# A change to a kernel

A Trainium2 kernel in raw Bass. Each change is traced through the code before it is run; then its result is given, and at the end why.

## The inputs

From the reference program:

~~~python
D_MODEL = 1024
BATCH = 1
SEQ = 512
DEPTH = 2
MLA_HEADS = 4
QK_NOPE_DIM = 128
QK_ROPE_DIM = 64
QK_HEAD_DIM = QK_NOPE_DIM + QK_ROPE_DIM
V_HEAD_DIM = 128
Q_LORA_RANK = 256
KV_LORA_RANK = 128
ROPE_THETA = 10000.0
SB_HEADS = 4
SB_HEAD_DIM = 128
D_FF = 2816
CONV_WIDTH = 3
BLOCK_Q = 128
SUB = 16
N_SUB = BLOCK_Q // SUB
EPS = 1e-6
N_MOD = 6
MLA_WIDTH = MLA_HEADS * V_HEAD_DIM
SB_WIDTH = SB_HEADS * SB_HEAD_DIM
IN_SPLITS = (Q_LORA_RANK, KV_LORA_RANK, QK_ROPE_DIM, SB_WIDTH, SB_WIDTH, SB_WIDTH, D_MODEL, D_MODEL)
D_IN = sum(IN_SPLITS)
IN_SPLIT_POINTS = [sum(IN_SPLITS[:i + 1]) for i in range(len(IN_SPLITS) - 1)]
CTX_LEN = 256
GRID_W = 64
N_MIXERS = 2
N_HEADS = 16
N_KV_HEADS = 4
HEAD_DIM = D_MODEL // N_HEADS
KV_GROUP = N_HEADS // N_KV_HEADS
ROPE_PAIRS_PER_AXIS = HEAD_DIM // 4
Q_BLOCK = 128
CONV_WIDTH_2 = 31
CONV_PAD = CONV_WIDTH_2 // 2
D_FF_2 = (((8 * D_MODEL + 2) // 3 + 255) // 256) * 256
N_CONV_LAYERS = (DEPTH + N_MIXERS - 1) // N_MIXERS
def setup_inputs(seed=0):
    out = dict(first_inputs(seed))
    for name, value in second_inputs(seed + 1).items():
        if name != "x":
            out[name + "_2"] = value
    return out
def setup_inputs(seed=0):
    import zlib
    import numpy as np
    out = dict(_drawn_inputs(seed))
    spreads = {}
    factors = {'g_norm1': 8.0,
     'b_in': 6.863,
     'g_q_lat': 8.0,
     'g_kv_lat': 8.0,
     'g_q_head': 8.0,
     'g_k_head': 8.0,
     'g_norm2': 6.708,
     'b_conv': 6.88,
     'conv_b_pw1_2': 64.0,
     'conv_b_dw_2': 200.0,
     'conv_ln_g_2': 23.632,
     'conv_ln_b_2': 64.0,
     'conv_b_pw2_2': 64.0,
     'attn_q_g_2': 64.0,
     'attn_k_g_2': 64.0,
     'ctx_2': 4.085,
     'c_ctx_2': 4.177,
     'b_mod_2': 8.0,
     'norm_g_2': 6.834,
     'conv_w_pw1_2': 2.775,
     'conv_w_dw_2': 2.767,
     'attn_wq_2': 2.731,
     'attn_wk_2': 2.722}
    for name, (base, spread) in spreads.items():
        noise = np.random.default_rng([zlib.crc32(name.encode()), seed]).standard_normal(out[name].shape)
        drawn = base * np.exp(spread * noise) if base else spread * noise
        out[name] = __import__('jax').numpy.asarray(drawn.astype(out[name].dtype))
    for name, factor in factors.items():
        out[name] = (out[name] * factor).astype(out[name].dtype)
    return out
~~~

## The kernel

This version passes the check below. Parts that the changes do not touch are left out, as marked.

~~~python
import math
import numpy as np
import concourse.bass as bass
from concourse import mybir
ALU = mybir.AluOpType
ACT = mybir.ActivationFunctionType
AX = mybir.AxisListType
F32 = mybir.dt.float32
F32R = mybir.dt.float32r
I32 = mybir.dt.int32
P = 128
EPS = 1e-6
# ... lines 13 to 18 left out
        self.at = {}
# ... lines 20 to 22 left out
        self.squares, self.square_free = [], {}
        self.h_reader, self.h_before = [None], {}
        self.tmp_slot = {}
    def mark(self, name, *event, by=1):
        self.raised[name] = self.raised.get(name, 0) + by
        assert (name, event) not in self.at, (name, event)
        self.at[name, event] = self.raised[name]
        return self.sems[name], by
    def ready(self, name, *event):
        if self.known is None:
            return self.sems[name], self.at.get((name, event), 1)
        return self.sems[name], self.known[name, event]
def constants(theta, rope_half, seq, grid_w, pairs):
    i = np.arange(P)
    cols, at = [], {}
    def put(name, a):
        at[name] = (sum(c.shape[1] for c in cols), a.shape[1])
# ... lines 40 to 55 left out
    pair = (i % 64) // 2
    where = np.where((pair < pairs)[:, None], (t // grid_w)[None, :], (t % grid_w)[None, :]).astype(np.float32)
# ... lines 58 to 60 left out
def write(nc, a, out, tally):
    mark, ready = tally.mark, tally.ready
    _, SEQ, D = a["x"].shape
    CTX = a["ctx_2"].shape[1]
    DEPTH = a["w_in"].shape[0]
    KD = D // P
# ... lines 67 to 75 left out
    TAPS = a["conv_w_dw_2"].shape[1]
    QUADS = 4
    PAD = TAPS // 2
    CUTS = np.cumsum([0, 256, 128, 64, 512, 512, 512, D, D]).tolist()
    C_QL, C_KV, C_KR, C_Q, C_K, C_V, C_GM, C_GS, _ = CUTS
# ... lines 81 to 92 left out
    def vector(name, src, n, dup=False):
        row = vec_at[name] = sum(r[1] for r in vec_rows)
# ... lines 95 to 121 left out
    VEC = sum(r[1] for r in vec_rows)
    VT = -(-VEC // P)
    vcols = sb("vcols", [VEC])
    def vec(name, i=0, n=1):
        c = vec_at[name] + i
        return vcols[:, c:c + n]
    def const(name, lo=0, n=None):
        c, w = CST[name]
        return cst[:, c + lo:c + (w if n is None else lo + n)]
    KB = 1024
    small = sb("small", [48])
    tap_cols = sb("tap_cols", [4, QUADS, KD])
# ... lines 134 to 137 left out
    hl_base = nc.sbuf_base
# ... lines 139 to 144 left out
    SQ = [sb(f"sq{i}", [SEQ]) for i in range(2)]
# ... lines 146 to 159 left out
    def at(name, kb, shape, dt=F32):
        size = int(np.prod(shape)) * 4
        assert kb * KB + size <= 80 * KB, name
        return nc.alloc_sbuf_tensor_at(name, [P, *shape], dt, offset=int(base + kb * KB))
# ... lines 164 to 198 left out
    SPAN = SEQ + PAD + CTX
    C_AT = SEQ + PAD
    PE_FIRST = TAPS - 4 * QUADS
    def pe_from(j):
        return PE_FIRST
    JT = [nc.alloc_sbuf_tensor_at(f"both_tmp{i}", [P, SPAN], F32, offset=int(kc_base + 3136 * i)) for i in range(TM)]
    TMP = {**{("one", i): x for i, x in enumerate(TB)}, **{("both", i): x for i, x in enumerate(JT)}}
    SL = [nc.alloc_sbuf_tensor_at(f"both_gate{i}", [P, BOTH], F32, offset=int(tmp_base + 4 * BOTH * i)) for i in range(2)]
# ... lines 207 to 213 stand in the diff
    YB = at("YB", 24, [KD, BOTH])
    vt_c = [at(f"vt_c{i}", 16 + i, [CTX]) for i in range(2)]
    KT = (SEQ + CTX) // P
    q_parts = at("q_parts", 0, [2 * KD, SEQ], F32R)
    k_hi, k_lo = at("k_hi", 32, [KVH, SEQ + CTX], F32R), at("k_lo", 44, [KVH, SEQ + CTX], F32R)
    v_parts = at("v_parts", 56, [KT, KVH, 3, HD], F32R)
    heads_in = [at(f"heads_in{i}", 74 + 2 * i, [SEQ]) for i in range(3)] + [spare]
    p2 = [nc.alloc_sbuf_tensor_at(f"p2{i}", [P, SEQ + CTX], F32, offset=int(hl_base + 8 * KB + 3 * KB * i)) for i in range(2)]
# ... lines 222 to 236 left out
    PS = nc.alloc_psum_tensor("PS", [P, 8, 512], F32)
# ... lines 238 to 240 left out
    for row, n, src, dup in vec_rows:
        while n:
# ... lines 243 to 250 left out
            row, n = row + k, n - k
    for n in (["bank_full%d" % b for b in range(8)] + ["bank_free%d" % b for b in range(8)]
              + ["raw_in%d" % r for r in range(RAW)]
              + ["w0_in%d" % i for i in range(KD)] + SIGNALS):
        tally.sems[n] = nc.alloc_semaphore(n)
    bank_of, use_of, uses = tally.banks, {}, {}
    holder, turn_of = {}, {"work": 0}
    slabs, split_no, release = [], {}, {}
    def full(job):
        return ready("bank_full%d" % bank_of[job], *job)
    def free(job):
        return tally.sems["bank_free%d" % bank_of[job]], use_of[job]
    def fill(job):
        return mark("bank_full%d" % bank_of[job], *job)
    def empty(job):
        return tally.sems["bank_free%d" % bank_of[job]], 1
    def bank(job, n=SEQ):
        if n > SEQ:
            return banks2(job, n)
        return PS[:, bank_of[job], 0:n]
# ... lines 271 to 294 left out
    WARM = 8
    def by_pool(key):
        return key[0] in BLOCK_1_SLABS or key[0:2] == ("dn", 1)
    def low_ready(key):
        return ready("w_low_pool" if by_pool(key) else "w_low", key)
    block_cm = nc.Block()
    block = block_cm.__enter__()
# ... lines 302 to 308 stand in the diff
            if ring in ("work", "pair"):
                size = 2 if ring == "pair" else 1
                b = turn_of["work"]
                b += b % size
                b %= 6
                turn_of["work"] = (b + size) % 6
            else:
                b, size = {"stat": 6, "mod": 7}[ring], 1
            begin_at(job, b, size)
# ... lines 318 to 338 left out
        def gemm(job, w, xh, xl, n, cols=slice(0, P), start=True, stop=True, each=None):
# ... lines 340 to 346 left out
        def linear(job, key, src, n):
# ... lines 348 to 350 left out
            gemm(job, w, Hh, Hl, n).then_inc(*fill(job))
            release[key] = full(job)
            mods()
        def both(job, w, i, cols, x, c, first, last, streams="xc"):
# ... lines 355 to 359 left out
        def linear_both(job, src, c_tag, kind="split"):
# ... lines 361 to 366 left out
            mm.then_inc(*fill(job))
            release[job] = full(job)
        def linear_pair_both(tag, *two):
# ... lines 370 to 377 left out
            for s, t in (("x", tag), ("c", c_tag)):
                for i in range(KD):
                    pe.wait_ge(*ready("h_low", t, i))
                    for (job, _, _), w in zip(two, ws):
                        mm = both(job, w, i, slice(0, P), (Hh[:, i, :], Hl[:, i, :]), (hc[0][:, i, :], hc[1][:, i, :]),
                                  i == 0, i == KD - 1, s)
                        if s == "c" and i == KD - 1:
                            mm.then_inc(*fill(job))
                            release[job] = full(job)
        def linear_pair(tag, n, *two):
# ... lines 388 to 393 left out
            for i in range(KD):
                pe.wait_ge(*ready("h_low", tag, i))
                for (job, _, _), w in zip(two, ws):
                    mm = three(bank(job, n), w[0][:, i, :], w[1][:, i, :], Hh[:, i, 0:n], Hl[:, i, 0:n],
                               i == 0, i == KD - 1)
                    if i == KD - 1:
                        mm.then_inc(*fill(job))
# ... lines 401 to 403 left out
        def stat(job, parts, n, matrix="ones"):
            for ev, lo, hi, first, final in parts:
                if first:
                    begin(job, "stat" if stream(job) == "x" else "mod")
                pe.wait_ge(*ready("squares", ev))
# ... lines 409 to 412 left out
                if final:
                    mm.then_inc(*fill(job))
                    tally.square_free[ev] = lambda: full(job)
                else:
                    mm.then_inc(*mark("squares_used", ev))
                    tally.square_free[ev] = lambda ev=ev: ready("squares_used", ev)
        def token_stat(job, part, n, first, final):
            for t in range(n // P):
# ... lines 421 to 431 stand in the diff
                                      const("ident"))
                mm.then_inc(*fill(job))
            keep_warm(fill_in[1])
        def summed_stat(tag, c, n):
            job, ev = ("ss", tag), (tag, c)
            if c > 0:
                i = len(tally.squares) % 2
                tally.squares.append(ev)
                tally.square_free[ev] = lambda: ready("sums", ev)
            if c == KD - 1:
                begin(job, "stat" if stream(job) == "x" else "mod")
                pe.wait_ge(*ready("sums", (tag, c - 1)))
                token_stat(job, STATS[stream(job)][0], n, True, False)
# ... lines 445 to 450 stand in the diff
            else:
                stat(("ss", tag), [((tag, c), 0, P, c == 0, c == KD - 1)], n)
            if c == KD - 1 and tag in WARM_AFTER:
                keep_warm(WARM_AFTER[tag])
        def norm_stats(tag, c):
# ... lines 456 to 462 stand in the diff
            if holder.get(b):
                pe.wait_ge(*free(holder[b]))
            holder[b] = None
            for _ in range(count):
                pe.matmul(PS[:, b, :], const("ident"), cst[:, 0:512], start=True, stop=True)
# ... lines 468 to 486 left out
        def mod_total(block_of):
# ... lines 488 to 494 left out
            mm.then_inc(*fill(job))
# ... lines 496 to 503 left out
        def mod_turn(block_of):
            job = ("mod_t", *block_of)
            begin(job)
            pe.wait_ge(*free(("mod", *block_of)))
            for q in range(4):
                mm = pe.transpose(bank(job)[:, q * P:(q + 1) * P], mod_row[:, q * P:(q + 1) * P], const("ident"))
            mm.then_inc(*fill(job))
        def mods():
            pace[0] += 1
            if queue and pace[0] % pace[1] == 0:
                what, block_of, r = queue.pop(0)
                if what == "rows":
                    pe.wait_ge(*ready("mod_w_in", block_of, r))
                    mm = mod_rows(block_of, r, mod_w)
                    if r == KD - 1:
                        mm.then_inc(*fill(("mod", *block_of)))
# ... lines 520 to 532 left out
        def load_x(s):
            n = NS[s]
            for c in range(KD):
# ... lines 536 to 541 left out
                mm.then_inc(*fill(job))
        def to_tokens(job, src):
# ... lines 544 to 546 left out
            mm.then_inc(*fill(job))
        def last_turns(j):
            tag = ("post", ("ffn", 1, "x"))
            job, ev = ("ss", tag), (tag, j)
# ... lines 551 to 560 left out
            if j == KD - 1:
                begin(job, "stat")
                pe.wait_ge(*ready("sums", (tag, j - 1)))
                pe.wait_ge(*ready("squares", ev))
# ... lines 565 to 568 left out
                mm.then_inc(*fill(job))
# ... lines 570 to 582 left out
        def ffn_both():
            tag, w2 = ("f", 0, "x"), a["ffn_w2_2"][0]
            for lo, hi in F_GROUPS:
# ... lines 586 to 592 left out
                for j in range(KD):
# ... lines 594 to 604 left out
                    mm.then_inc(*fill(job))
# ... lines 606 to 610 left out
        def down(name, w_src, half, n, stat_tag, after=None):
            for j in range(KD):
# ... lines 613 to 624 left out
                mm.then_inc(*fill(job))
# ... lines 626 to 631 left out
            if half == 1 and stat_tag:
                norm_stat(stat_tag, KD - 1, n)
                token_rows(stat_tag)
        def conv_both():
            for j in range(KD):
                w = {x: a["conv_w_pw1_2"][0, :, c0 + j * P:c0 + (j + 1) * P] for x, c0 in (("a", 0), ("g", D))}
                if j == 0:
                    linear_pair_both(("n", 0, "x"), *((("pw1" + x, "x", j), w[x], "split") for x in "ag"))
                else:
# ... lines 641 to 660 stand in the diff
                if j > 1:
                    linear_both(("pw2", "x", j), pw2(j), ("ln", "c"))
# ... lines 663 to 682 stand in the diff
        def attention_inputs():
            tag, c_tag = ("n", 1, "x"), ("n", 1, "c")
            wk = lambda p: a["attn_wk_2"][0, :, p * P:(p + 1) * P]
            linear_pair_both(tag, *((("k2", "x", p), wk(p), "split") for p in range(2)))
            jobs = attention_jobs
# ... lines 688 to 703 left out
        def head_stat(one):
# ... lines 705 to 709 left out
            pe.matmul(bank(job), const("swap_pair"), head_in(one)[:, :], start=True, stop=True).then_inc(*fill(job))
        def ctx_key_stat(g):
            stat(("ss", "k2", "c", g), [(("k2", "c", g), 0, P, True, True)], CTX, "blocks")
        def values_turned(job, n):
# ... lines 714 to 719 left out
            mm.then_inc(*fill(("turned", *job)))
# ... lines 721 to 731 left out
        def up_latents(l):
# ... lines 733 to 735 left out
            for h in range(HEADS):
# ... lines 737 to 739 left out
                three(bank(job), w[0][:, 0, c], w[1][:, 0, c], kv_h[:, :], kv_l[:, :], True, True).then_inc(*fill(job))
            wv = [x[:, 0, :].rearrange("p (h two c) -> p h two c", h=HEADS, two=2)[:, :, 1, :] for x in w]
            for t in range(QT):
# ... lines 743 to 747 left out
                pe.matmul(o, kv_h[:, tile], wv[1], start=False, stop=True, skip_group_check=True)\
                  .then_inc(*fill(job))
            release[key] = full(job)
            W = NOPE + ROPE
            for pair in range(2):
# ... lines 753 to 759 left out
                for h in range(2):
                    job = ("qn", l, 2 * pair + h)
                    begin(job)
                    gemm(job, w, ql_h, ql_l, SEQ, slice(h * P, (h + 1) * P)).then_inc(*fill(job))
                job = ("qr", l, pair)
                begin(job)
                gemm(job, w, ql_h, ql_l, SEQ, slice(2 * P, 3 * P)).then_inc(*fill(job))
                release[key] = full(job)
        def stick_scores(l, h):
            for job, kbs in zip([("z", l, h, i) for i in range(3)], ((0,), (1, 3), (2,))):
# ... lines 770 to 778 left out
                mm.then_inc(*fill(job))
# ... lines 780 to 1029 left out
    def first_slab(tag):
        return {"n1": ("kv", tag[1]), "n2": ("up", tag[1], 0, 0), "f": ("up1", *tag[1:], 0), "ln": ("pw2", tag[1], 0),
                "n": (("pw1a", "k2")[tag[1]] if tag[0] == "n" else "", tag[-1], 0)}[tag[0]]
# ... lines 1033 to 1043 left out
    def _(dve):
# ... lines 1045 to 1050 left out
        sr, newton = {"x": None, "c": None}, {"x": None, "c": None}
        tmp_free, tmp_n = {}, {"one": 0, "both": 0}
        def after(inst, name, *event):
            inst.then_inc(*mark(name, *event))
            return tally.sems[name], tally.at[name, event]
        def own(inst):
            chain_n[0] += 1
            return after(inst, "dve_chain", chain_n[0])
        def ahead(key):
            for k, i in slabs_ahead(key, done):
                mod_work(done[0])
                if by_pool(k):
                    continue
                src, high = halves(slab_of[k], raw[number[k] % RAW], Wh[i])
                _, low = halves(slab_of[k], raw[number[k] % RAW], Wl[i])
                dve.wait_ge(*ready("w_high", k))
                dve.tensor_tensor(low, src, high.bitcast(F32), ALU.subtract).then_inc(*mark("w_low", k))
# ... lines 1068 to 1106 left out
        def tmp(event, ring="one"):
# ... lines 1108 to 1113 left out
        def rstd(job, n, count):
            s = stream(job)
            tag, by_token = job[1], job[1] in BY_TOKEN
            v, y, t, r = (TOKENS if by_token else STATS)[s]
            n = n // P if by_token else n
            sums_over[job] = count, newton[s]
            dve.wait_ge(*ready("stat_ln", job))
            if newton[s]:
                dve.wait_ge(*newton[s])
            dve.tensor_scalar(v[:, 0:n], bank(job, n), 1.0 / count, EPS, ALU.mult, ALU.add).then_inc(*empty(job))
            dve.wait_ge(*free(job))
            dve.wait_ge(*ready("stat_y", job))
            done_ = own(dve.tensor_tensor(t[:, 0:n], y[:, 0:n], y[:, 0:n], ALU.mult))
            dve.wait_ge(*done_)
            done_ = own(dve.scalar_tensor_tensor(t[:, 0:n], v[:, 0:n], -0.5, t[:, 0:n], ALU.mult, ALU.mult))
            dve.wait_ge(*done_)
            if sr[s] and not by_token:
                dve.wait_ge(*sr[s])
            root_ = dve.scalar_tensor_tensor(r[:, 0:n], t[:, 0:n], 1.5, y[:, 0:n], ALU.add, ALU.mult)
            done_ = after(root_, "stat_r", tag) if by_token else own(root_)
            dve.wait_ge(*done_)
            newton[s] = done_
        def sum_squares(tag, c):
            if 0 < c < KD - 1:
                s, ev = stream(("ss", tag)), (tag, c)
# ... lines 1139 to 1144 left out
        def scaled(o, x, g, n, rows=slice(0, P), s="x", r=None):
            return dve.scalar_tensor_tensor(o, x, g, STATS[s][3][rows, 0:n] if r is None else r, ALU.mult, ALU.mult)
        def norm_to_h(tag, n, g, sh, gains=None, ring="one"):
# ... lines 1148 to 1161 left out
            for c in range(KD):
                slot[c], o = tmp(("h", tag, c), ring)
                one = scaled(o[:, 0:n], XS[s][:, c, 0:n], g(c), n, s=s, r=bank(("r", tag), n) if by_token else None)
                if by_token:
                    one.then_inc(*(empty(("r", tag)) if c == KD - 1 else mark("h_pre", tag, c)))
# ... lines 1167 to 1171 left out
        def norms_to_h(kind, l, ring="both"):
# ... lines 1173 to 1194 left out
        def post_norm(tag, n, src, gg, ring="one"):
            s = tag[-1]
            row, prev = ("r", ("post", tag)), None
            dve.wait_ge(*full(row))
            x = XS[s]
            def add(c, i, t):
# ... lines 1201 to 1203 left out
            for c in range(KD):
# ... lines 1205 to 1208 left out
                else:
                    t.then_inc(*empty(row))
# ... lines 1211 to 1220 left out
        def conv_both():
# ... lines 1222 to 1226 left out
            def gate(j):
# ... lines 1228 to 1232 left out
                if j >= 2:
                    dve.wait_ge(*ready("shifted", j - 2, 3, 3))
                dve.scalar_tensor_tensor(u[:, PAD:PAD + SEQ], bank(a_), b, SL[j % 2][:, 0:SEQ], ALU.add, ALU.mult)
                dve.scalar_tensor_tensor(u[:, C_AT + PAD:C_AT + PAD + CTX], bank(a_, BOTH)[:, SEQ:], b, SL[j % 2][:, SEQ:],
                                         ALU.add, ALU.mult).then_inc(*empty(a_))
                dve.wait_ge(*free(a_))
            def add_pe_taps(j, own_taps):
                dve.wait_ge(*own_taps)
                dve.wait_ge(*full(("taps", j)))
                dve.tensor_tensor(CV[:, j, :], CV[:, j, :], bank(("taps", j), SPAN), ALU.add).then_inc(*empty(("taps", j)))
            gate(0)
            for j in range(KD):
# ... lines 1245 to 1249 left out
                for tap in range(2, pe_from(j)):
                    if tap == 5 and j > 0:
                        add_pe_taps(j - 1, own_taps)
                    if tap in (4, 8) and j + 1 < KD:
                        ahead(("pw1a" if tap == 4 else "pw1g", "x", j + 1))
                    dve.wait_ge(*t[tap % 2])
                    t[tap % 2] = own(dve.scalar_tensor_tensor(accs[tap % 2], u[:, tap:tap + SPAN], vec("w_dw", tap * KD + j),
                                                              accs[tap % 2], ALU.mult, ALU.add))
                dve.wait_ge(*t[0])
                dve.wait_ge(*t[1])
# ... lines 1260 to 1267 stand in the diff
                for c in range(KD):
                    ins = dve.scalar_tensor_tensor(CV[:, c, where[s]], bank(job, n), -1.0 / D, CV[:, c, where[s]],
                                                   ALU.mult, ALU.add)
                    ins.then_inc(*(empty(job) if c == KD - 1 else mark("centred", s, c)))
# ... lines 1272 to 1282 stand in the diff
            for j in range(KD):
                ahead(("pw2", "x", j))
                for s in ("x", "c"):
                    sum_squares(("post", ("conv", s)), j - 1)
            post_norms(("conv",), 0, 8)
        def post_norms(tag, l, what):
            for s in ("x", "c"):
                rstd(("ss", ("post", (*tag, s))), NS[s], D)
# ... lines 1291 to 1293 left out
        def ffn_both():
            norms_to_h("f", 0)
            for lo, hi in F_GROUPS:
                for f in range(lo, hi):
# ... lines 1298 to 1303 left out
                    dve.tensor_tensor(o[:, 0:BOTH], SL[f % 2][:, :], bank(u3, BOTH), ALU.mult).then_inc(*empty(u3))
                    dve.wait_ge(*ready("g_high", "both", f))
                    low_of(gb_l[:, f - lo, :], gb_h[:, f - lo, :], i, BOTH, "g_low", "both", f)
                for j in range(KD):
# ... lines 1308 to 1313 left out
                    if lo > 0:
                        dve.wait_ge(*full(job))
                        dve.wait_ge(*free(("dn_both", 0, j)))
                        dve.tensor_tensor(YB[:, j, :], YB[:, j, :], bank(job, BOTH), ALU.add).then_inc(*empty(job))
            post_norms(("ffn", 0), 0, 9)
        def ffn_2(l, s):
# ... lines 1320 to 1322 left out
            for half in range(2):
                for f in range(half * FH, (half + 1) * FH):
# ... lines 1325 to 1330 left out
                    dve.tensor_tensor(o[:, 0:n], sl[f % 2][:, 0:n], bank(u3, n), ALU.mult).then_inc(*empty(u3))
                    dve.wait_ge(*ready("g_high", *name, f))
                    low_of(g_l[:, f % FH, 0:n], g_h[:, f % FH, 0:n], i, n, "g_low", *name, f)
                for j in range(KD):
# ... lines 1335 to 1337 left out
                    if half == 1:
# ... lines 1339 to 1341 left out
                        dve.tensor_tensor(Y[:, j, 0:n], Y[:, j, 0:n], bank(job, n), ALU.add).then_inc(*empty(job))
# ... lines 1343 to 1345 left out
        def y_to_tokens(j):
            job = ("yt", j)
            dve.wait_ge(*full(job))
            dve.tensor_copy(YT[:, :, j * P:(j + 1) * P], bank(job).rearrange("p (t c) -> p t c", c=P)).then_inc(*empty(job))
        def last_norm():
# ... lines 1351 to 1354 left out
            dve.tensor_scalar(v, PS[:, bank_of[job], 0:QT], 1.0 / D, EPS, ALU.mult, ALU.add).then_inc(*empty(job))
# ... lines 1356 to 1369 left out
        def copy_tokens(job, n):
# ... lines 1371 to 1373 left out
            dve.tensor_copy(dst[:, :, c * P:(c + 1) * P], bank(job, n).rearrange("p (t c) -> p t c", c=P))\
               .then_inc(*empty(job))
        def rope(job, buf, n):
            dve.wait_ge(*full(job))
            i, o = tmp(("rope", job))
            dve.tensor_tensor(o[:, 0:n], bank(job, n), turnS[:, 0:n], ALU.mult).then_inc(*empty(job))
# ... lines 1380 to 1434 left out
        def vec_columns(tiles):
            for v0 in range(tiles[0], tiles[-1] + 1, 4):
                job = ("vec", v0)
                lo, hi = v0 * P, min(v0 + 4, tiles[-1] + 1) * P
                hi = min(hi, VEC)
# ... lines 1440 to 1503 left out
        for l in range(DEPTH):
# ... lines 1505 to 1641 left out
            for half in range(2):
                for f in range(half * FH, (half + 1) * FH):
                    ups = [("up", l, s, f) for s in range(2)]
                    tok = [None, None]
                    for tap in (1, 0):
                        for s in range(2):
# ... lines 1648 to 1652 left out
                            lag = 2 - tap
# ... lines 1654 to 1685 left out
        for n in range(len(tiles) + 10):
# ... lines 1687 to 1704 left out
            if 0 <= n - 5 < len(tiles):
# ... lines 1706 to 1710 left out
                if n % 2 == 0:
                    dve.wait_ge(*ready("pt2_high", "ctx", u))
                    dve.tensor_tensor(pt2_lo[u % 2][:, QT:, :], bank(("pt2_ctx", u)).rearrange("p (k c) -> p k c", k=KT - QT),
                                      pt2_hi[u % 2][:, QT:, :].bitcast(F32), ALU.subtract).then_inc(*empty(("pt2_ctx", u)))
# ... lines 1715 to 1726 left out
    def _(act):
# ... lines 1728 to 1731 left out
        def own(inst):
            chain_n[0] += 1
            inst.then_inc(*mark("act_chain", chain_n[0]))
            return tally.sems["act_chain"], chain_n[0]
        def ahead(key):
            for k, i in slabs_ahead(key, done):
                n = number[k]
                src, high = halves(slab_of[k], raw[n % RAW], Wh[i])
                act.wait_ge(*ready("raw_in%d" % (n % RAW), k))
                if done[0] >= WS:
                    act.wait_ge(*release[keys[done[0] - WS]])
                act.activation(high, src, ACT.Copy).then_inc(*mark("w_high", k))
        table_set = [None]
        def ln_and_exp():
            if table_set[0] != LN_AND_EXP:
                act.preload_act_table_set(LN_AND_EXP)
                table_set[0] = LN_AND_EXP
        def silu(o, src, **kw):
            table_set[0] = None
            return act.activation(o, src, ACT.Silu, **kw)
        def evict(job, o, n, func=ACT.Copy, bias=None, scale=1.0):
# ... lines 1753 to 1756 left out
            act.activation(o, bank(job, n), func, scale=scale, **kw).then_inc(*empty(job))
        def square(event, src, n, rows=slice(0, P), bias=0.0):
            if event[1] == KD - 2 and ("ss", event[0]) in sums_over:
                ln_and_exp()
            if event[0] in SUMMED and event[1] == 0:
# ... lines 1762 to 1764 left out
                act.activation(STATS[stream(job)][0][:, 0:n], src, ACT.Square, bias=bias).then_inc(*mark("squares", event))
# ... lines 1766 to 1768 left out
            if i >= 2:
                act.wait_ge(*tally.square_free[tally.squares[i - 2]]())
            act.activation(SQ[i % 2][rows, 0:n], src, ACT.Square, bias=bias).then_inc(*mark("squares", event))
# ... lines 1772 to 1790 left out
        def norm_to_h(tag, n, sh, between=None):
# ... lines 1792 to 1794 left out
            if tally.h_before.get(tag):
                act.wait_ge(*full(tally.h_before[tag]))
            if between:
                between()
            for c in range(KD):
                act.wait_ge(*(free(("r", tag)) if tag in BY_TOKEN and c == KD - 1 else ready("h_pre", tag, c)))
# ... lines 1801 to 1811 left out
        def conv_both():
            norms_to_h("n", 0, lambda c: free(("x_t", "c", c)))
            for j in range(KD):
                ahead(("pw1a", "x", j))
                ahead(("pw1g", "x", j))
# ... lines 1817 to 1834 stand in the diff
            for j in range(KD):
                job = ("pw2", "x", j)
                ahead(job)
                act.wait_ge(*full(job))
                for x, lo, hi in (("x", 0, SEQ), ("c", SEQ, BOTH)):
                    square((("post", ("conv", x)), j), bank(job, BOTH)[:, lo:hi], hi - lo, bias=vec("b_pw2", j))
                evict(job, YB[:, j, :], BOTH, ACT.Identity, vec("b_pw2", j))
# ... lines 1842 to 1846 left out
        def ffn_both():
            norms_to_h("f", 0, lambda c: ready("x_new", ("conv", "c"), c))
            for lo, hi in F_GROUPS:
                for f in range(lo, hi):
# ... lines 1851 to 1857 left out
                    if f == lo and lo > 0:
                        act.wait_ge(*full(("dn_both", F_GROUPS[F_GROUPS.index((lo, hi)) - 1][0], KD - 1)))
# ... lines 1860 to 1873 left out
        def ffn_2(l, s):
# ... lines 1875 to 1905 left out
            act.activation(y, PS[:, bank_of[job], 0:QT], ACT.Ln, scale=1.0 / D, bias=const("eps")).then_inc(*mark("stat_ln", job))
# ... lines 1907 to 2176 left out
    def _(pool):
        for i, (o, src) in enumerate(pieces[1]):
            pool.dma_start(o, src).then_inc(*mark("vec_in_rest", *([i] if i + 1 < len(pieces[1]) else []), by=16))
# ... lines 2180 to 2188 left out
        for g in range(4):
            for i in range(4):
                one = pool.tensor_copy(tap_cols[32 * i:32 * i + 32, g, :, :],
                                       w_dw[32 * g:32 * g + 32, PE_FIRST + i:PE_FIRST + i + 4 * QUADS - 3:4, :])
                one.then_inc(*mark("tap_cols", g, i))
                pool.wait_ge(*ready("tap_cols", g, i))
        pool.wait_ge(*full(("dn", 1, DEPTH - 1, "x", 1, KD - 1)))
        for j in range(KD):
            if j >= 2:
                pool.wait_ge(*full(("taps", j - 2)))
            w = tap_cols[:, :, :, j].rearrange("p g q -> p q g").unsqueeze(3).broadcast_to([P, QUADS, 4, 32])
            fold = const("fold").unsqueeze(1).unsqueeze(1).broadcast_to([P, QUADS, 4, 32])
            pool.tensor_tensor(WQ[j % 2][:, :, :, :], fold, w, ALU.mult).then_inc(*mark("tap_weights", j))
        def own(inst, *event):
            inst.then_inc(*mark("ctx_parts", *event))
            return ready("ctx_parts", *event)
        pool.wait_ge(*ready("x_new", ("ffn", 0, "x"), KD - 1))
# ... lines 2206 to 2229 left out
    def _(sp):
        def load_x(s):
            for t in range(NS[s] // P):
                last = t == NS[s] // P - 1
                sp.dma_start(xin[s][:, t, :], (a["x"] if s == "x" else a["ctx_2"])[0, t * P:(t + 1) * P, :])\
                  .then_inc(*mark("x_in", s, *([] if last else [t]), by=16))
        cv_in = lambda o, v: (o, v.rearrange("(p t) -> p t", t=KD))
        sp.dma_start(cst[:, :], cst_dram[:, :]).then_inc(*mark("const_in", by=16))
        loads = [cv_in(cvec[2][:, 0, :], a["c_2"][0]), cv_in(cvec[2][:, 1, :], a["c_ctx_2"]),
                 cv_in(cvec[1][:, 0, :], a["c"][0])]
        for i, (o, src) in enumerate(loads):
            sp.dma_start(o, src).then_inc(*mark("c_in", *([] if i == 2 else [i]), by=16))
        sp.dma_start(pos_i[:, :], a["positions"][0:1, :].broadcast_to([P, SEQ])).then_inc(*mark("pos_in", by=16))
        load_x("x")
        def load_slab(n, src, k, w, key):
            o = raw[n % RAW][:, 0:k * w].rearrange("p (k c) -> p k c", k=k)
            for lo, hi, piece in src:
                last = [] if hi == w else [lo]
                sp.dma_start(o[:, :, lo:hi], piece).then_inc(*mark("raw_in%d" % (n % RAW), key, *last, by=16))
        for r in range(KD):
            if r == KD - 1:
                for n, (key, src, k, w, _) in enumerate(slabs[0:2]):
                    load_slab(n, src, k, w, key)
            sp.dma_start(w0[r][:, :], a["w_ada"][0, :, 0:FIRST].rearrange("(p t) c -> p t c", t=KD)[:, r, :])\
# ... lines 2254 to 2267 stand in the diff
            while mod_units and n >= (before[2] + 5 if before else 4):
                block_of, r, _ = unit = mod_units.pop(0)
                if before:
                    if summed_mod(before[0]):
                        sp.wait_ge(*ready("mod_sum", *before[0:2]))
                    elif before[1] == KD - 1:
                        sp.wait_ge(*full(("mod", *before[0])))
                    else:
                        sp.wait_ge(*ready("mod_w_used", *before[0:2]))
# ... lines 2277 to 2279 left out
                sp.dma_start(mod_w[:, :], w_mod.rearrange("(p t) c -> p t c", t=KD)[:, r, :])\
                  .then_inc(*mark("mod_w_in", block_of, r, by=16))
            if key == ("up", DEPTH - 1, 1, 3):
                sp.wait_ge(*full(("wo", DEPTH - 1, KD - 1)))
                load_x("c")
            if key == ("up", DEPTH - 1, 0, 0):
                sp.wait_ge(*ready("rotated", ("swap", "q", DEPTH - 1, 1)))
                sp.dma_start(turnC[:, :], turn_dram[:, 0:SEQ]).then_inc(*mark("turn_in", 0, by=16))
                sp.dma_start(turnS[:, :], turn_dram[:, SEQ:2 * SEQ]).then_inc(*mark("turn_in", by=16))
# ... lines 2289 to 2291 left out
            if n >= RAW:
                sp.wait_ge(*low_ready(slabs[n - RAW][0]))
            if n >= 2:
                load_slab(n, src, k, w, key)
        for t in range(QT):
            sp.wait_ge(*ready("out_rows", t))
            sp.dma_start(out[0, t * P:(t + 1) * P, :], XT[:, t, :]).then_inc(*mark("stored", t, by=16))
        sp.wait_ge(*ready("stored", QT - 1))
    block_cm.__exit__(None, None, None)
# ... lines 2301 to 2307 stand in the diff
NAMES = ("x c positions w_ada b_ada g_norm1 w_in b_in g_q_lat w_uq g_kv_lat w_ukv g_q_head g_k_head w_branch_mla "
         "w_branch_sb w_out g_norm2 w_up w_conv b_conv w_down c_2 ctx_2 c_ctx_2 w_mod_2 b_mod_2 norm_g_2 "
         "conv_w_pw1_2 conv_b_pw1_2 conv_w_dw_2 conv_b_dw_2 conv_ln_g_2 conv_ln_b_2 conv_w_pw2_2 conv_b_pw2_2 "
         "attn_wq_2 attn_wk_2 attn_wv_2 attn_wo_2 attn_q_g_2 attn_k_g_2 ffn_w1_2 ffn_w3_2 ffn_w2_2").split()
def kernel(**inputs):
# ... lines 2313 to 2316 left out
    for _ in range(2):
# ... lines 2318 to 2321 left out
        tally = Tally(known)
# ... lines 2323 to 2326 left out
~~~

## The check

Each version is built for the chip and then run in the instruction-level simulator with its race detector on. The run must end, and the outputs must be finite and agree with the reference within bounds. A version can fail by a data race, a semaphore race, a deadlock, NaN or inf, wrong values, a read of memory that it has not written, or a refusal by the build. The simulator fills memory that was never written with NaN and refuses most reads of bytes that still belong to an earlier tile.

## Change 1, to the kernel above

~~~diff
--- before.py
+++ after.py
@@ -207,7 +207,7 @@
     U = [at(f"U{i}", 3.25 * i, [SPAN + 2 * PAD]) for i in range(2)]
     CV = at("CV", 6.5, [KD, SPAN])
     UQ_W = SPAN + 4 * (QUADS - 1)
-    UQ = at("UQ", 31, [4, UQ_W])
+    UQ = [at("UQ", 31, [4, UQ_W]), nc.alloc_sbuf_tensor_at("UQ_last", [P, 4, UQ_W], F32, offset=int(hl_base - 16 * KB))]
     WQ = [at(f"WQ{i}", 44 + 3 * i, [QUADS, 4, 32]) for i in range(2)]
     F_GROUPS = [(max(0, hi - 4), hi) for hi in range(FC - 4 * (FC // 4), FC + 1, 4) if hi > 0]
     gb_h, gb_l = at("gb_h", 0, [4, BOTH], F32R), at("gb_l", 12, [4, BOTH], F32R)
@@ -302,7 +302,7 @@
     NS = {"x": SEQ, "c": CTX}
     SUMMED = ([("n2", l) for l in range(DEPTH)] + [("n1", 1), ("n", 0, "x"), ("post", ("att", "x")), ("post", ("ffn", 1, "x"))]
               + [("post", (*y, x)) for y in (("conv",), ("ffn", 0)) for x in "xc"])
-    BY_TOKEN = [t for t in SUMMED if t != ("post", ("ffn", 1, "x"))]
+    BY_TOKEN = [t for t in SUMMED if t != ("post", ("ffn", 1, "x"))] + [("ln", s) for s in "xc"]
     @block.tensor
     def _(pe):
         def begin(job, ring="work"):
@@ -421,11 +421,12 @@
                 mm = pe.matmul(PS[:, bank_of[job], t:t + 1], part[:, t * P:(t + 1) * P], const("ones", 0, 1),
                                start=first and t == 0, stop=final, skip_group_check=True)
             return mm
-        def token_rows(*tags, fill_in=(1, 2)):
-            keep_warm(fill_in[0])
+        def token_rows(*tags, fill_in=(1, 2), rings=None):
+            if fill_in[0]:
+                keep_warm(fill_in[0])
             for tag in tags:
                 job, s = ("r", tag), stream(("ss", tag))
-                begin(job)
+                begin(job, rings[s] if rings else "work")
                 pe.wait_ge(*ready("stat_r", tag))
                 for t in range(NS[s] // P):
                     mm = pe.transpose(bank(job)[:, t * P:(t + 1) * P], TOKENS[s][3][:, t:t + 1].broadcast_to([P, P]),
@@ -445,6 +446,20 @@
                 pe.wait_ge(*ready("squares", ev))
                 token_stat(job, SQ[i], n, False, True).then_inc(*fill(job))
                 tally.square_free[ev] = lambda: full(job)
+        def chunk_stat(tag, c, n):
+            job, ev = ("ss", tag), (tag, c)
+            if c == 0:
+                begin(job)
+            i = len(tally.squares) % 2
+            tally.squares.append(ev)
+            pe.wait_ge(*ready("squares", ev))
+            mm = token_stat(job, SQ[i], n, c == 0, c == KD - 1)
+            if c == KD - 1:
+                mm.then_inc(*fill(job))
+                tally.square_free[ev] = lambda: full(job)
+            else:
+                mm.then_inc(*mark("squares_used", ev))
+                tally.square_free[ev] = lambda: ready("squares_used", ev)
         def norm_stat(tag, c, n):
             if tag in SUMMED:
                 summed_stat(tag, c, n)
@@ -456,7 +471,7 @@
             for s in ("x", "c"):
                 one = (tag[0], (*tag[1][:-1], s)) if tag[0] == "post" else (*tag[:-1], s)
                 norm_stat(one, c, NS[s])
-        WARM_AFTER = {("n1", 0): WARM, ("ln", "c"): 4, ("f", 0, "c"): 4, ("n", 1, "c"): 4, ("f", 1, "x"): WARM}
+        WARM_AFTER = {("n1", 0): WARM, ("f", 0, "c"): 4, ("n", 1, "c"): 4, ("f", 1, "x"): WARM}
         def keep_warm(count=WARM):
             b = turn_of["work"]
             turn_of["work"] = (b + 1) % 6
@@ -641,20 +656,27 @@
                     for x in "ag":
                         linear_both(("pw1" + x, "x", j), w[x], ("n", 0, "c"))
                     quad_taps(j - 1)
-            for c in range(KD):
-                if c == KD - 1:
-                    quad_taps(c)
-                for s, ring in (("x", "stat"), ("c", "mod")):
+            def mean_of(s, chunks):
+                n, job = NS[s], ("mean", s)
+                at_s = slice(0, SEQ) if s == "x" else slice(C_AT, SPAN)
+                for c in chunks:
                     if c == 0:
-                        begin(("mean", s), ring)
-                    pe.wait_ge(*free(("taps", c)))
-                    at_s = slice(0, SEQ) if s == "x" else slice(C_AT, SPAN)
-                    mm = pe.matmul(bank(("mean", s), NS[s]), const("ones"), CV[:, c, at_s], start=c == 0, stop=c == KD - 1,
+                        begin(job, "stat" if s == "x" else "mod")
+                    pe.wait_ge(*(ready("last_taps") if (s, c) == ("x", KD - 1) else free(("taps", c))))
+                    mm = pe.matmul(bank(job, n), const("ones"), CV[:, c, at_s], start=c == 0, stop=c == KD - 1,
                                    skip_group_check=True)
                     if c == KD - 1:
-                        mm.then_inc(*fill(("mean", s)))
+                        mm.then_inc(*fill(job))
+            mean_of("x", range(KD - 1))
+            quad_taps(KD - 1, "x")
+            mean_of("c", range(4))
+            quad_taps(KD - 1, "c")
+            mean_of("x", [KD - 1])
+            mean_of("c", range(4, KD))
             for s in ("x", "c"):
-                pre(("ln", s), NS[s])
+                for c in range(KD):
+                    chunk_stat(("ln", s), c, NS[s])
+            token_rows(("ln", "x"), ("ln", "c"), fill_in=(0, 4), rings={"x": "stat", "c": "mod"})
             pw2 = lambda j: a["conv_w_pw2_2"][0, :, j * P:(j + 1) * P]
             linear_pair_both(("ln", "x"), *((("pw2", "x", j), pw2(j), "split") for j in range(2)))
             for j in range(1, KD):
@@ -663,20 +685,23 @@
                 norm_stats(("post", ("conv", "x")), j - 1)
             norm_stats(("post", ("conv", "x")), KD - 1)
             token_rows(*(("post", ("conv", s)) for s in "xc"), fill_in=(1, 4))
-        def quad_taps(j):
-            job = ("taps", j)
-            begin(job, "pair")
-            pe.wait_ge(*ready("shifted", j, 3, 3))
-            pe.wait_ge(*ready("tap_weights", j))
+        def quad_taps(j, streams="xc"):
+            job, taps = ("taps", j), UQ[j // (KD - 1)]
+            if "x" in streams:
+                begin(job, "pair")
+                pe.wait_ge(*ready("tap_weights", j))
+            pe.wait_ge(*ready({"xc": "shifted", "x": "shifted_x", "c": "shifted_c"}[streams], j, 3, 3))
             b, first = bank_of[job], (pe_from(j) - PE_FIRST) // 4
-            for at_s, o in ((slice(0, SEQ), PS[:, b, :]), (slice(C_AT, SPAN), PS[:, b + 1, PAD:PAD + CTX])):
+            for x, at_s, o in (("x", slice(0, SEQ), PS[:, b, :]), ("c", slice(C_AT, SPAN), PS[:, b + 1, PAD:PAD + CTX])):
+                if x not in streams:
+                    continue
                 for q in range(first, QUADS):
                     lag = 4 * (q - first)
                     for g in range(4):
                         mm = pe.matmul(o[32 * g:32 * g + 32, :], WQ[j % 2][:, q, g, :],
-                                       UQ[:, g, at_s.start + lag:at_s.stop + lag], start=q == first, stop=q == QUADS - 1,
+                                       taps[:, g, at_s.start + lag:at_s.stop + lag], start=q == first, stop=q == QUADS - 1,
                                        skip_group_check=True)
-            mm.then_inc(*fill(job))
+            mm.then_inc(*(fill(job) if "c" in streams else mark("taps_x")))
         def pre(tag, n):
             for c in range(KD):
                 norm_stat(tag, c, n)
@@ -1260,8 +1285,15 @@
                 own_taps = tmp_free[i] = own(dve.tensor_tensor(accs[0], accs[0], accs[1], ALU.add))
                 if j + 1 < KD:
                     gate(j + 1)
-            add_pe_taps(KD - 1, own_taps)
             where = {"x": slice(0, SEQ), "c": slice(C_AT, SPAN)}
+            last_taps = ("taps", KD - 1)
+            dve.wait_ge(*own_taps)
+            dve.wait_ge(*ready("taps_x"))
+            dve.tensor_tensor(CV[:, KD - 1, where["x"]], CV[:, KD - 1, where["x"]], bank(last_taps), ALU.add)\
+               .then_inc(*mark("last_taps"))
+            dve.wait_ge(*full(last_taps))
+            dve.tensor_tensor(CV[:, KD - 1, where["c"]], CV[:, KD - 1, where["c"]],
+                              PS[:, bank_of[last_taps] + 1, PAD:PAD + CTX], ALU.add).then_inc(*empty(last_taps))
             for s in ("x", "c"):
                 job, n = ("mean", s), NS[s]
                 dve.wait_ge(*full(job))
@@ -1272,11 +1304,17 @@
             for s in ("x", "c"):
                 tag, n, slot = ("ln", s), NS[s], {}
                 high, lo = h_of(tag)
-                rstd(("ss", tag), n, D)
+                row = ("r", tag)
+                if s == "x":
+                    rstd(("ss", tag), n, D)
+                dve.wait_ge(*full(row))
                 for c in range(KD + 1):
                     if c < KD:
                         slot[c], o = tmp((tag, c), "both")
-                        sr[s] = after(scaled(o[:, 0:n], CV[:, c, where[s]], vec("ln_g", c), n, s=s), "ln_pre", tag, c)
+                        scaled(o[:, 0:n], CV[:, c, where[s]], vec("ln_g", c), n, s=s, r=bank(row, n))\
+                            .then_inc(*(empty(row) if c == KD - 1 else mark("ln_pre", tag, c)))
+                    if s == "x" and c == 1:
+                        rstd(("ss", ("ln", "c")), CTX, D)
                     if c > 0:
                         dve.wait_ge(*ready("h_high", tag, c - 1))
                         low_of(lo[:, c - 1, 0:n], high[:, c - 1, 0:n], slot[c - 1], n, "h_low", tag, c - 1)
@@ -1817,18 +1855,19 @@
                 if j >= 2:
                     act.wait_ge(*free(("pw1a", "x", j - 2)))
                 evict(("pw1g", "x", j), SL[j % 2][:, :], BOTH, ACT.Sigmoid, vec("b_pw1", KD + j))
+            ahead(first_slab(("ln", "x")))
+            ln_and_exp()
             where = {"x": slice(0, SEQ), "c": slice(C_AT, SPAN)}
             for s in ("x", "c"):
                 for c in range(KD):
                     act.wait_ge(*(free(("mean", s)) if c == KD - 1 else ready("centred", s, c)))
                     square((("ln", s), c), CV[:, c, where[s]], NS[s])
-            for s in ("x", "c"):
                 root(("ss", ("ln", s)), NS[s])
-            ahead(first_slab(("ln", "x")))
             act.wait_ge(*full(tally.h_before["ln", "x"]) if tally.h_before.get(("ln", "x")) else full(("pw1g", "x", KD - 1)))
+            act.wait_ge(*own(silu(small[:, 24:25], const("eps"))))
             for s in ("x", "c"):
                 for c in range(KD):
-                    act.wait_ge(*ready("ln_pre", ("ln", s), c))
+                    act.wait_ge(*(free(("r", ("ln", s))) if c == KD - 1 else ready("ln_pre", ("ln", s), c)))
                     o = tb((("ln", s), c))[:, 0:NS[s]]
                     act.wait_ge(*own(silu(o, o, bias=vec("ln_b", c))))
                     act.activation(h_of(("ln", s))[0][:, c, :], o, ACT.Copy).then_inc(*mark("h_high", ("ln", s), c))
@@ -2254,14 +2293,22 @@
               .then_inc(*mark("w0_in%d" % r, by=16))
         def shifted_copies(j):
             sp.wait_ge(*free(("pw1a", "x", j)))
-            if j >= 1:
+            if j == KD - 1:
+                sp.wait_ge(*full(("pw1g", "x", j)))
+            elif j >= 1:
                 sp.wait_ge(*full(("taps", j - 1)))
             w = SPAN + TAPS - 4 - pe_from(j)
+            if j < KD - 1:
+                copies(j, "shifted", 0, w)
+            else:
+                copies(j, "shifted_x", 0, C_AT)
+                copies(j, "shifted_c", C_AT, w)
+        def copies(j, signal, lo, hi):
             for g in range(4):
                 for i in range(4):
-                    sp.dma_start(UQ[32 * i:32 * i + 32, g, 0:w],
-                                 U[j % 2][32 * g:32 * g + 32, pe_from(j) + i:pe_from(j) + i + w])\
-                      .then_inc(*mark("shifted", j, g, i, by=16))
+                    sp.dma_start(UQ[j // (KD - 1)][32 * i:32 * i + 32, g, lo:hi],
+                                 U[j % 2][32 * g:32 * g + 32, pe_from(j) + i + lo:pe_from(j) + i + hi])\
+                      .then_inc(*mark(signal, j, g, i, by=16))
         number = {s[0]: i for i, s in enumerate(slabs)}
         before = None
         for n, (key, src, k, w, kind) in enumerate(slabs):
@@ -2301,7 +2348,7 @@
 BLOCK_1_SLABS = set("kv kr ql q ukv uq k v gm gs bm bs wo up".split())
 SIGNALS = """const_in vec_in vec_in_rest mod_w_in mod_w_used mod_sum c_in pos_in x_in turn_in c_act angle sines
 w_high w_low w_low_pool w_used squares squares_used sums stat_ln stat_y h_pre h_high h_low x_new
-shifted tap_weights tap_cols centred ln_pre stat_r
+shifted shifted_x shifted_c taps_x last_taps tap_weights tap_cols centred ln_pre stat_r
 g_high g_low hidden gate conv_last rotated kr_scaled qr_scaled kv_scaled kv_high kv_low ql_scaled ql_high
 ql_low minus_abs log_part log_terms stick_w ysb_high neg_max p_scaled pt_used ym_high merged merged_high
 merged_low head_scaled high_parts low_parts ctx_parts v_high pt2_high neg_max2 p2_scaled sum_inverse pt2_used query_gain y2_high y2_other y2_low y_gained out_rows stored dve_chain act_chain""".split()
~~~

### Trace

1. The diff, in order.
   - `UQ` becomes a list; the second buffer sits at `hl_base - 16 * KB`.
   - `BY_TOKEN` gains `("ln","x")` and `("ln","c")`.
   - `token_rows` gains `rings` and allows an empty warm-up.
   - `chunk_stat` is new: SQ slots, a work bank, `squares_used`.
   - `WARM_AFTER` loses `("ln","c")`.
   - PE `conv_both`: the means are reordered, the last `quad_taps` is split by stream, and the ln statistics go by token.
   - `quad_taps` takes `streams`; new signals are `shifted_x`, `shifted_c` and `taps_x`.
   - DVE: the last tap add is split (`last_taps`), and ln scaling reads a PSUM row.
   - ACT: `ahead` and the table load move up, `root` moves into the loop, a dummy Silu goes to `small[:, 24:25]`.
   - SP: the last copies are split by column. `SIGNALS` gains four names.

2. Sizes. SPAN = 512+15+256 = 783, C_AT = 527, PE_FIRST = 15, UQ_W = 795. One buffer takes 4·795·4 = 12720 bytes per partition. From `hl_base - 16384` it ends 3664 bytes below `hl_base`, so it stays beneath the tensor that starts there. Index `j // 7` is 0 for j = 0..6 and 1 for j = 7, alike in `quad_taps` and `copies`.

3. Whose bytes lie under `UQ_last`? The allocations just before `hl_base` are left out. The name and a 16 KiB size ([8, 512] fp32) fit `Hh`. If it is `Hh`, its last readers are the pw1 matmuls of j = 7. SP now waits `full(("pw1g","x",j))`, raised by the last matmul of that GEMM, after pw1a in PE order; the Trainium skill says matmuls start and complete in program order. The next writer is ACT's `h_high` copy. It follows `ln_pre`, which follows DVE's `full(row)`, raised by a PE transpose after both parts of `quad_taps(7)`. Both directions are ordered for that owner; any other owner cannot be tested here.

4. Copies for j = 7. `shifted_x` fills columns 0:527 and `shifted_c` 527:795. The x taps read up to 512+12 = 524; the context taps read 527..795. Every column is written first. The source ends at 15+3+795 = 813 = SPAN + 2·PAD, the width of U. `free(("pw1a","x",7))` covers both gate writes, so x copies that touch context columns 542..544 are ordered too. Each new semaphore gets 16 DMAs of 16, and the wait at (3,3) is for all 256, so no partial count satisfies it.

5. U reuse: `gate(j)` waits `shifted, j-2`, at most 5, which still exists. Dropping `full(("taps", 6))` for j = 7 loses only the guard on the shared UQ, which this trip does not write. Pool's wait on `full(("taps", j-2))` reaches taps 5 and is unaffected.

6. Last taps in PSUM. The x part begins the pair and writes bank b; it raises `taps_x`. The context part writes bank b+1 at 15:271 and raises `fill(job)`. DVE reads bank b after `taps_x` while PE may write b+1: different banks, no collision. DVE then waits `full(last_taps)` before reading b+1 and raises `empty`. `own_taps` is waited before the in-place adds. The gap columns 512:527 of CV are no longer added, and no mean, square or scale reads them.

7. Can the new mean order lock? PE: mean x 0..6 waits `free(("taps", 6))`, raised by DVE inside trip 7 at tap 5 after `quad_taps(6)`, already issued. Next come quad x, mean c 0..3, quad c. Mean x 7 waits `last_taps`, needing `taps_x`; mean c 7 waits `free(taps 7)`, needing quad c. Each producer precedes its waiter. The means live in banks 6 and 7.

8. `chunk_stat`. Trip c = 0 takes a work bank; t = 0 has start, t = 1..3 find clear bits and overwrite, trips 1..7 accumulate. By the Trainium skill's PSUM page, a start clears the whole bank's bits in the written quadrants, so only one start may occur: `first and t == 0` gives one. Slots: `len(tally.squares) % 2` before the append, as `summed_stat` does. PE order is x 0..7 then c 0..7; ACT squares in the same order. Closure variables are locals of each call. `square_free` is set for each event, the last being `full(job)`.

9. Cross-engine walk through ln. ACT squares x, `root` x (needs PE's x fill, available), squares c, `root` c. PE finishes c chunks without DVE's row. DVE: `rstd` x raises `stat_r`; PE transposes row x into bank 6, whose mean x was emptied by centring. DVE scales c = 0, low part waits as before, and at c = 1 runs `rstd` c, needing `root` c, already independent of DVE's ln loop. PE then writes row c in bank 7. PE's `keep_warm(4)` waits at most on holders that DVE or ACT free without later PE work. No cycle.

10. Does `rstd` under `BY_TOKEN` fit? n becomes 4 for x and 2 for c, matching the columns `token_stat` writes. `root` is not printed; other by-token tags pass through it. `scaled` has CV in SBUF and `bank(row, n)` in PSUM: one PSUM tensor input, legal. The row is emptied at c = 7, and ACT waits `free(row)` there instead of `ln_pre` 7, so the count matches.

11. DVE read after write: CV is centred by DVE and read by `scaled`. For each stream the row follows `stat_r`, `stat_ln`, ACT's squares, and the `centred` or `free(mean)` waits. That orders it. Losing `sr[s]` drops a guard on STATS r, which ln no longer reads. TOKENS r is rewritten only after DVE has waited `full(row)`, hence after PE read it.

12. ACT's moved `ahead` for pw2 0: it waits for raw data and releases of earlier slabs. Previously it already had to finish before `h_high`, hence before DVE's ln loop ended and DVE's own pw2 `ahead`. Its newest release is that of `pw1g` 7, which is earlier work. SP's path to its raw data holds `shifted_copies` only up to j = 5, whose waits need only earlier work. The early table load is sound: Square needs no Silu table, and `silu` clears `table_set`.

13. `small[:, 24:25]` is written by the dummy Silu and its reader list is left out; its input `const("eps")` is loaded long before. Nothing printed conflicts.

14. Weighing. Counts, columns, banks and waits agree on the printed lines. The riskiest new access is the DMA into `UQ_last` below `hl_base`, closed for the likely owner by `sp.wait_ge(*full(("pw1g", "x", j)))` before it and by the row chain after it. The remaining doubt is the unprinted owner of those bytes and column 24 of `small`. The forecast is a pass.

Verdict before the run: it passes the check (chance of passing: 81 in 100).

### Result

The version passed the check. It also gave the right result on a Trainium2 chip.

## Why change 1 passed

A near version failed with a semaphore race:

~~~text
SemaphoreRace: SP (I-28143) increments semaphore 153:shifted from 1792 to 1808 and is not ordered after PE (I-8818)'s wait for it >= 1792, which can be met by SP (I-28105) (incremented it to 1552), SP (I-28106) (incremented it to 1568), SP (I-28107) (incremented it to 1584), SP (I-28108) (incremented it to 1600), SP (I-28109) (incremented it to 1616), SP (I-28110) (incremented it to 1632), SP (I-28111) (incremented it to 1648), SP (I-28112) (incremented it to 1664), SP (I-28113) (incremented it to 1680), SP (I-28114) (incremented it to 1696), SP (I-28115) (incremented it to 1712), SP (I-28116) (incremented it to 1728), SP (I-28117) (incremented it to 1744), SP (I-28118) (incremented it to 17 [cut]
~~~

From that version to this one:

~~~diff
--- before.py
+++ after.py
@@ -691,5 +691,5 @@
                 begin(job, "pair")
                 pe.wait_ge(*ready("tap_weights", j))
-            pe.wait_ge(*ready("shifted" if "c" in streams else "shifted_x", j, 3, 3))
+            pe.wait_ge(*ready({"xc": "shifted", "x": "shifted_x", "c": "shifted_c"}[streams], j, 3, 3))
             b, first = bank_of[job], (pe_from(j) - PE_FIRST) // 4
             for x, at_s, o in (("x", slice(0, SEQ), PS[:, b, :]), ("c", slice(C_AT, SPAN), PS[:, b + 1, PAD:PAD + CTX])):
@@ -2303,5 +2303,5 @@
             else:
                 copies(j, "shifted_x", 0, C_AT)
-                copies(j, "shifted", C_AT, w)
+                copies(j, "shifted_c", C_AT, w)
         def copies(j, signal, lo, hi):
             for g in range(4):
@@ -2349,5 +2349,5 @@
 SIGNALS = """const_in vec_in vec_in_rest mod_w_in mod_w_used mod_sum c_in pos_in x_in turn_in c_act angle sines
 w_high w_low w_low_pool w_used squares squares_used sums stat_ln stat_y h_pre h_high h_low x_new
-shifted shifted_x taps_x last_taps tap_weights tap_cols centred ln_pre stat_r
+shifted shifted_x shifted_c taps_x last_taps tap_weights tap_cols centred ln_pre stat_r
 g_high g_low hidden gate conv_last rotated kr_scaled qr_scaled kv_scaled kv_high kv_low ql_scaled ql_high
 ql_low minus_abs log_part log_terms stick_w ysb_high neg_max p_scaled pt_used ym_high merged merged_high
~~~

The place most likely to break is the count on `shifted`. Each trip adds 16 DMAs of 16, so trips 0 to 6 bring it to 1792, and PE waits for 1792 in `quad_taps(6)`.

For j = 7 the change drops `full(("taps", j - 1))`, which had kept SP's next increments behind that PE wait. The new `full(("pw1g","x",j))` does not: PE issues `linear_both(("pw1" + x, "x", j)...)` before `quad_taps(j - 1)`.

The near version ran `copies(j, "shifted", C_AT, w)` in that place. Its message matches: SP I-28143 raises `shifted` from 1792 to 1808, unordered after PE I-8818's wait for 1792. An increment that such a wait does not count must be ordered after the wait or after the increments that it counts; this one is ordered after neither.

Here `copies(j, "shifted_c", C_AT, w)` and the stream-keyed `ready(...)` put the last copies on their own semaphores. `shifted` stops at 1792, while `shifted_x` and `shifted_c` each reach 256 once. For trips 1 to 6 the `elif j >= 1` branch keeps the old wait. In the kernel before the change the same `full(("taps", j - 1))` protected trip 7 too.

The trace in hindsight. The forecast was right. Step 4 came nearest: each new semaphore gets "16 DMAs of 16" and its wait is for all 256, but it did not test the increments against PE's earlier wait at 1792.

Step 5 is false in saying that dropping the wait "loses only the guard on the shared UQ". That wait also kept SP's trip 7 increments of `shifted` after PE's wait for 1792; the separate signals replace that.

Step 3 guessed the owner of the bytes below `hl_base`. Steps 10 and 13 rested on left-out lines: `root`, and the readers of `small[:, 24:25]`. The simulator pass and the right result on the chip show no harm from either buffer in those runs, but do not name the owner.

To carry over. When a change drops a wait on a DMA's issuing queue because the data buffer became private, check whether that wait also ordered increments of a shared semaphore after another engine's wait on an earlier count.
